# A change to a kernel

A Trainium2 kernel in Tile. Each change is traced through the code before it is run; then its result is given, and at the end why.

## The inputs

From the reference program:

~~~python
D_MODEL = 2048
BATCH = 1
SEQ = 256
DEPTH = 2
N_MIXERS = 2
N_SSD_LAYERS = (DEPTH + 1) // 2
N_DSA_LAYERS = DEPTH // 2
DN_ALPHA = (2.0 * DEPTH) ** 0.25
DN_BETA = (8.0 * DEPTH) ** -0.25
LN_EPS = 1e-5
RMS_EPS = 1e-6
SSD_EXPAND = 2
SSD_D_INNER = SSD_EXPAND * D_MODEL
SSD_HEAD_DIM = 64
SSD_N_HEADS = SSD_D_INNER // SSD_HEAD_DIM
SSD_N_GROUPS = 8
SSD_HEADS_PER_GROUP = SSD_N_HEADS // SSD_N_GROUPS
SSD_D_STATE = 128
SSD_D_CONV = 4
SSD_CHUNK = 256
SSD_CONV_DIM = SSD_D_INNER + 2 * SSD_N_GROUPS * SSD_D_STATE
SSD_IN_DIM = SSD_D_INNER + SSD_CONV_DIM + SSD_N_HEADS
SSD_NORM_GROUP = SSD_D_INNER // SSD_N_GROUPS
DSA_N_HEADS = 32
DSA_HEAD_DIM = 128
DSA_WIDTH = DSA_N_HEADS * DSA_HEAD_DIM
DSA_Q_RANK = 512
DSA_KV_RANK = 256
IDX_N_HEADS = 16
IDX_HEAD_DIM = 64
IDX_TOPK = 256
Q_BLOCK = 128
DSA_IN_DIM = DSA_Q_RANK + DSA_KV_RANK + IDX_HEAD_DIM + IDX_N_HEADS + DSA_WIDTH
kernel_name = 'hybrid_ssd_dsa_deepnorm'
~~~

The reference program's inputs, by name, type and shape:

~~~text
x: float32 [1, 256, 2048]
ssd_w_in: float32 [1, 2048, 10304]
ssd_conv_w: float32 [1, 4, 6144]
ssd_conv_b: float32 [1, 6144]
ssd_dt_bias: float32 [1, 64]
ssd_a_log: float32 [1, 64]
ssd_d_skip: float32 [1, 64]
ssd_norm_g: float32 [1, 4096]
ssd_w_out: float32 [1, 4096, 2048]
dsa_w_in: float32 [1, 2048, 4944]
dsa_q_norm_g: float32 [1, 512]
dsa_kv_norm_g: float32 [1, 256]
dsa_w_uq: float32 [1, 512, 4096]
dsa_w_uk: float32 [1, 32, 256, 128]
dsa_w_uv: float32 [1, 32, 256, 128]
dsa_w_idx_q: float32 [1, 512, 1024]
dsa_w_out: float32 [1, 4096, 2048]
ln_g: float32 [2, 2048]
ln_b: float32 [2, 2048]
~~~

## The kernel

This version passes the check below. Parts that the changes do not touch are left out, as marked.

~~~python
import math
from contextlib import ExitStack
import concourse.bass as bass
import concourse.tile as tile
from concourse import mybir
from concourse.masks import make_identity
from concourse._compat import with_exitstack
F32 = mybir.dt.float32
F32R = mybir.dt.float32r
I32 = mybir.dt.int32
AF = mybir.ActivationFunctionType
ALU = mybir.AluOpType
PSUM = bass.MemoryType.PSUM
P = 128
T = 256
D = 2048
KT = D // P
NG = 8
NH1 = 64
NH2 = 32
NIX = 16
ALPHA = 4.0 ** 0.25
LN_EPS = 1e-5
RMS_EPS = 1e-6
ATT_SCALE = 128.0 ** -0.5
BIG = 1.5e38
GONE = -3.4e38
MAGIC = 1597463007.0
# ... lines 29 to 32 left out
PC_CONV = 0
PC_NORM = 240
PC_SKIP = 272
PC_LNG = 304
PC_LNB = 320
PC_QG = 336
PC_KVG = 340
PC_N = 342
RAW = 3
SPLIT = 4
EARLY = 4
class Unit:
    def __init__(self, src, width, pe):
        self.src, self.width, self.pe = src, width, pe
class Stream:
    def __init__(self, nc, wraw, whi, wlo):
        self.nc, self.wraw, self.whi, self.wlo = nc, wraw, whi, wlo
        self.units, self.starts, self.active = [], {}, []
        self.raws, self.parts = {}, {}
        self.pos = self.ready = 0
        self.limit = 1 << 30
    def add(self, src, width, pe):
        self.units.append(Unit(src, width, pe))
        return len(self.units) - 1
    def side(self, i, gen):
        self.starts.setdefault(i, []).append(gen)
    def load(self, i):
        if i < len(self.units):
            u = self.units[i]
            r = self.wraw.tile([P, 1024], F32, tag="raw", name=f"raw{i}")
            self.nc.sync.dma_start(r[:, :u.width], u.src)
            self.raws[i] = r
    def convert(self, i, eng):
        if i < len(self.units):
            w = self.units[i].width
            r = self.raws.pop(i)
            h = self.whi.tile([P, 1024], F32R, tag="hi", name=f"hi{i}")
            l = self.wlo.tile([P, 1024], F32R, tag="lo", name=f"lo{i}")
            self.nc.scalar.activation(h[:, :w], r[:, :w], AF.Copy)
            eng.tensor_sub(l[:, :w], r[:, :w], h[:, :w].bitcast(F32))
            self.parts[i] = (h, l)
        self.load(i + RAW)
    def convert_to(self, end, eng=None):
        while self.ready < min(end, self.limit):
            self.convert(self.ready, eng or self.nc.vector)
            self.ready += 1
    def run(self, end):
        while self.pos < end:
            i = self.pos
            self.convert_to(i + SPLIT)
            self.units[i].pe(*self.parts.pop(i))
            self.active += [fn(*a) for fn, *a in self.starts.pop(i, [])]
            self.active = [g for g in self.active if next(g, self) is not self]
            self.pos += 1
    def drain(self):
        for g in self.active:
            for _ in g:
                pass
        self.active = []
@with_exitstack
def trunk_kernel(ctx: ExitStack, tc: tile.TileContext, x, xt, w1, wdt, dtp, prm, wo1,
# ... lines 94 to 96 left out
    cpool = ctx.enter_context(tc.tile_pool(name="cpool", bufs=1))
    big = ctx.enter_context(tc.tile_pool(name="big", bufs=1))
    wraw = ctx.enter_context(tc.tile_pool(name="wraw", bufs=RAW))
    whi = ctx.enter_context(tc.tile_pool(name="whi", bufs=SPLIT))
    wlo = ctx.enter_context(tc.tile_pool(name="wlo", bufs=SPLIT))
    dram = ctx.enter_context(tc.tile_pool(name="dram", bufs=1, space=bass.MemoryType.DRAM))
    p_acc = ctx.enter_context(tc.tile_pool(name="p_acc", bufs=3, space=PSUM))
    p_y = ctx.enter_context(tc.tile_pool(name="p_y", bufs=2, space=PSUM))
    p_m = ctx.enter_context(tc.tile_pool(name="p_m", bufs=2, space=PSUM))
    p_s = ctx.enter_context(tc.tile_pool(name="p_s", bufs=1, space=PSUM))
    st = Stream(nc, wraw, whi, wlo)
    v = nc.vector
    def acc_tile(name):
        return p_acc.tile([P, 512], F32, tag="acc", name=name)
    def y_tile(name):
        return p_y.tile([P, 512], F32, tag="y", name=name)
    def m_tile(name):
        return p_m.tile([P, 512], F32, tag="m", name=name)
    def s_tile(name):
        return p_s.tile([P, 512], F32, tag="s", name=name)
    xT = big.tile([P, KT, 2 * T], F32R, tag="A", name="xT")
    scr = big.tile([P, 8192], F32, tag="C", name="scr")
    xr = scr[:, 0:4096].rearrange("p (k t) -> p k t", k=KT)
    w_dt = scr[:, 4096:5120].rearrange("p (k c) -> p k c", k=KT)
    par = cpool.tile([P, PC_N], F32, tag="par", name="par")
    dtb = cpool.tile([NH1, 2], F32, tag="dtb", name="dtb")
    nc.sync.dma_start(xr[:, 0:2, :], xt[:, 0:2, :])
    nc.gpsimd.dma_start(w_dt, wdt)
    nc.sync.dma_start(xr[:, 2:6, :], xt[:, 2:6, :])
    nc.gpsimd.dma_start(xr[:, 6:11, :], xt[:, 6:11, :])
    nc.sync.dma_start(xr[:, 11:16, :], xt[:, 11:16, :])
    nc.gpsimd.dma_start(dtb, dtp)
    nc.gpsimd.dma_start(par, prm)
    ident = cpool.tile([P, P], F32, tag="ident", name="ident")
    make_identity(nc, ident)
    cmask = cpool.tile([P, 384], F32, tag="cmask", name="cmask")
    nc.gpsimd.memset(cmask, 1.0)
    for a, w in ((0, 256), (256, 128)):
        nc.gpsimd.affine_select(out=cmask[:, a:a + w], in_=cmask[:, a:a + w], pattern=[[1, w]],
                                compare_op=ALU.is_ge, fill=0.0, base=0, channel_multiplier=-1)
    sel = cpool.tile([P, 2, 64], F32, tag="sel", name="sel")
    nc.gpsimd.memset(sel, 0.0)
    rowsel = cpool.tile([P, 2, P], F32, tag="rowsel", name="rowsel")
    nc.gpsimd.memset(rowsel, 1.0)
    rstdz = [cpool.tile([P, T], F32, tag=f"rstdz{k}", name=f"rstdz{k}") for k in range(2)]
    for k in range(2):
        nc.gpsimd.memset(sel[:, k, k:k + 1], 1.0 / 512.0)
        nc.gpsimd.affine_select(out=rowsel[:, k, :], in_=rowsel[:, k, :], pattern=[[0, P]],
                                compare_op=ALU.is_equal, fill=0.0, base=-k, channel_multiplier=1)
        nc.gpsimd.memset(rstdz[k], 0.0)
    convh = cpool.tile([P, 240], F32, tag="convh", name="convh")
    yg = [big.tile([P, KT, 2 * T], F32R, tag="B", name="yg0"), None]
    def rsqrt(pool, dst, val, n, w, tag):
        t = pool.tile([n, w], F32, tag=tag, name=tag)
        v.tensor_scalar(t.bitcast(I32), val.bitcast(I32), 1, None, op0=ALU.logical_shift_right)
        v.tensor_scalar(dst.bitcast(I32), t.bitcast(I32), -1, MAGIC, op0=ALU.mult, op1=ALU.add)
        for k in range(3):
            v.tensor_mul(t, dst, dst)
            v.scalar_tensor_tensor(t, t, -0.5, val, op0=ALU.mult, op1=ALU.mult)
            v.scalar_tensor_tensor(dst, t, 1.5, dst, op0=ALU.add, op1=ALU.mult)
            yield
    def rsqrt1(dst, val, t):
        v.tensor_scalar(t.bitcast(I32), val.bitcast(I32), 1, None, op0=ALU.logical_shift_right)
        v.tensor_scalar(dst.bitcast(I32), t.bitcast(I32), -1, MAGIC1, op0=ALU.mult, op1=ALU.add)
        for a in (A0, A1, A2):
            v.tensor_scalar(t, dst, dst, val, op0=ALU.mult, op1=ALU.mult)
            v.scalar_tensor_tensor(dst, t, -3.0 * a * a, dst, op0=ALU.add, op1=ALU.mult)
    def now(gen):
        for _ in gen:
            pass
    ssd = ExitStack()
    sp1 = ssd.enter_context(tc.tile_pool(name="sp1", bufs=1))
    sp2 = ssd.enter_context(tc.tile_pool(name="sp2", bufs=2))
    sp3 = ssd.enter_context(tc.tile_pool(name="sp3", bufs=3))
    acs_d = dram.tile([NH1, T], F32, tag="acs_d", name="acs_d")
    dtk = sp1.tile([P, 2, NH1], F32, tag="dtk", name="dtk")
    ask = sp1.tile([P, 2, NH1], F32, tag="ask", name="ask")
    p_dt = y_tile("p_dt")
    def small(k, n=T):
        return scr[0:NH1, 5120 + T * k:5120 + T * k + n]
    def dt_steps():
        x0, e, s, z, q, dtT, acs = (small(k) for k in range(7))
        an = small(7, 1)
        nc.scalar.activation(x0, p_dt[0:NH1, 0:T], AF.Identity, bias=dtb[:, 0:1])
        nc.scalar.activation(an, dtb[:, 1:2], AF.Exp)
        v.scalar_tensor_tensor(e, x0, -1.0, x0, op0=ALU.mult, op1=ALU.min)
        v.tensor_scalar_mul(an, an, -1.0)
        nc.scalar.activation(e, e, AF.Exp)
        v.tensor_scalar_add(s, e, 2.0)
        v.reciprocal(z, s)
# ... lines 187 to 191 left out
        for c in (15, 13, 11, 9, 7, 5, 3):
            v.scalar_tensor_tensor(q, q, 1.0 / c, z, op0=ALU.add, op1=ALU.mult)
            if c in (11, 5):
                yield
        yield
        v.scalar_tensor_tensor(q, q, 1.0, s, op0=ALU.add, op1=ALU.mult)
        v.tensor_scalar_max(x0, x0, 0.0)
        v.scalar_tensor_tensor(dtT, q, 2.0, x0, op0=ALU.mult, op1=ALU.add)
        v.tensor_scalar_mul(x0, dtT, an)
        v.tensor_tensor_scan(acs, x0, x0, 0.0, ALU.add, ALU.bypass)
        nc.gpsimd.dma_start(acs_d, acs)
        yield
        yield
        pt = m_tile("p_dtt")
        for k, src in enumerate((dtT, acs)):
            for h in range(2):
                o = k * 128 + h * 64
                nc.tensor.transpose(pt[:, o:o + 64], src[:, h * P:(h + 1) * P],
                                    ident[0:NH1, 0:NH1])
        yield
        v.tensor_copy(dtk.rearrange("p a b -> p (a b)"), pt[:, 0:128])
        v.tensor_copy(ask.rearrange("p a b -> p (a b)"), pt[:, 128:256])
        yield
        yg[1] = big.tile([P, KT, 2 * T], F32R, tag="C", name="yg1")
        yield
    def stream_w(half, cell, name):
        def pe(h, l):
            if half == 0:
                cell["ps"] = acc_tile(name)
            ps, src = cell["ps"][:, 0:T], cell["x"][0]
            for k in range(8):
                kt = half * 8 + k
                hk, lk = h[:, k * P:(k + 1) * P], l[:, k * P:(k + 1) * P]
                xh, xl = src[:, kt, 0:T], src[:, kt, T:2 * T]
                nc.tensor.matmul(ps, hk, xh, start=(kt == 0), stop=False)
                nc.tensor.matmul(ps, hk, xl, start=False, stop=False)
                nc.tensor.matmul(ps, lk, xh, start=False, stop=(kt == 15))
        return pe
    G = [dict() for _ in range(NG)]
    MS = {}
    def conv_steps(g, kind, ci, cc, cell):
        ps = cell["ps"]
        acc = sp3.tile([P, T], F32, tag="cacc", name=f"ca{cc}")
        rw = sp3.tile([P, T], F32, tag="craw", name=f"cr{cc}")
        def w(k):
            return convh[:, cc * 5 + k:cc * 5 + k + 1]
        nc.scalar.activation(acc, ps[:, 0:T], AF.Identity, scale=w(3), bias=w(4))
        nc.scalar.activation(rw, ps[:, 0:T], AF.Copy)
        yield
        for k in (2, 1, 0):
            d = 3 - k
            v.scalar_tensor_tensor(acc[:, d:], rw[:, :T - d], w(k), acc[:, d:],
                                   op0=ALU.mult, op1=ALU.add)
        yield
        nc.scalar.activation(rw, acc, AF.Tanh)
        yield
        if kind == "x":
            dst = sp2.tile([P, T], F32, tag="xs", name=f"xs{g}_{ci}", bufs=13)
        else:
            dst = sp1.tile([P, T], F32, tag=kind, name=f"{kind}{g}")
        v.scalar_tensor_tensor(dst, rw, 1.0, acc, op0=ALU.add, op1=ALU.mult)
        G[g][(kind, ci)] = dst
        yield
    def z_steps(g, ci, cell):
        ps = cell["ps"]
        th = sp3.tile([P, T], F32, tag="craw", name=f"zt{g}_{ci}")
        nc.scalar.activation(th, ps[:, 0:T], AF.Tanh, scale=0.5)
        yield
        zs = sp2.tile([P, T], F32, tag="zs", name=f"zs{g}_{ci}", bufs=4)
        v.scalar_tensor_tensor(zs, th, 1.0, ps[:, 0:T], op0=ALU.add, op1=ALU.mult)
        G[g][("z", ci)] = zs
        yield
    def cb_steps(g):
        pm = m_tile(f"cb{g}")
        b, c = G[g][("B", 0)], G[g][("C", 0)]
        nc.tensor.matmul(pm[:, 0:256], b[:, 0:P], c, start=True, stop=True)
        nc.tensor.matmul(pm[:, 256:384], b[:, P:T], c[:, P:T], start=True, stop=True)
        yield
        cm = sp2.tile([P, 384], F32, tag="cbm", name=f"cbm{g}")
        v.tensor_mul(cm, pm[:, 0:384], cmask)
        G[g]["cbm"] = cm
        yield
    def abc_steps(g, c):
        h = g * 8 + 2 * c
        a = sp3.tile([P, 2, T], F32, tag="abc", name=f"abc{h}")
        nc.gpsimd.dma_start(a, acs_d[h:h + 2, :].rearrange("(o h) t -> o h t", o=1)
                            .broadcast_to([P, 2, T]))
        G[g][("abc", c)] = a
        yield
    def m_steps(g, c):
        a = G[g].pop(("abc", c))
        es = []
        for k in range(2):
            hh = g * 8 + 2 * c + k
            e = sp3.tile([P, 384], F32, tag="E", name=f"E{hh}")
            v.tensor_scalar(e[:, 0:256], a[:, k, :], ask[:, 0, hh:hh + 1], 0.0,
                            op0=ALU.subtract, op1=ALU.min)
            v.tensor_scalar(e[:, 256:384], a[:, k, P:T], ask[:, 1, hh:hh + 1], 0.0,
                            op0=ALU.subtract, op1=ALU.min)
            es.append(e)
        yield
        for e in es:
            nc.scalar.activation(e, e, AF.Exp)
        yield
        ms = []
        for k, e in enumerate(es):
            hh = g * 8 + 2 * c + k
            m = sp2.tile([P, 384], F32, tag="M", name=f"M{hh}", bufs=4)
            cm = G[g]["cbm"]
            for s, a, b in ((0, 0, 256), (1, 256, 384)):
                v.scalar_tensor_tensor(m[:, a:b], e[:, a:b], dtk[:, s, hh:hh + 1], cm[:, a:b],
                                       op0=ALU.mult, op1=ALU.mult)
            ms.append(m)
        G[g][("M", c)] = ms
        yield
    def xst_steps(g, half):
        xsT = sp3.tile([P, 2, 2, P], F32, tag="xsT", name=f"xsT{g}_{half}")
        pm = m_tile(f"pxs{g}_{half}")
        for c in (0, 1):
            for s in (0, 1):
                o = (2 * c + s) * P
                nc.tensor.transpose(pm[:, o:o + P],
                                    G[g][("x", 2 * half + c)][:, s * P:(s + 1) * P], ident)
        yield
        nc.scalar.activation(xsT.rearrange("p c s k -> p (c s k)"), pm, AF.Copy)
        G[g][("xsT", half)] = xsT
        yield
    def y_steps(g, c):
        ms = G[g].pop(("M", c))
        py = y_tile(f"y{g}_{c}")
        xsT = G[g][("xsT", c // 2)]
        for s in (0, 1):
            ws = slice(s * 256, 256 + s * 128)
            for k in (0, 1):
                ks = slice(64 * k, 64 * k + 64)
                nc.tensor.matmul(py[ks, s * P:T], xsT[:, c % 2, s, ks], ms[k][:, ws],
                                 start=(s == 0), stop=(s == 1), skip_group_check=True)
        yield
        vt = G[g][("x", c)]
        j = PC_SKIP + g * 4 + c
        v.scalar_tensor_tensor(vt, vt, par[:, j:j + 1], py[:, 0:T], op0=ALU.mult, op1=ALU.add)
        v.tensor_mul(vt, vt, G[g].pop(("z", c)))
        yield
        sq = sp1.tile([P, T], F32, tag="sq", name=f"sq{g}_{c}")
        nc.scalar.activation(sq, vt, AF.Square)
        yield
        yield
        b, k = divmod(g, 2)
        if k == 0 and c == 0:
            MS[b] = s_tile(f"ms{b}")
        nc.tensor.matmul(MS[b][0:64, 0:T], sel[:, k, :], sq,
                         start=(k == 0 and c == 0), stop=(k == 1 and c == 3))
        yield
    def norm_steps(b):
        rs = rstdz[b % 2]
        ms = sp1.tile([2, T], F32, tag="msv", name=f"msv{b}")
        v.tensor_scalar_add(ms, MS[b][0:2, 0:T], 4.0 * RMS_EPS)
        yield from rsqrt(sp1, rs[0:2, :], ms, 2, T, "rq")
        yield
        yield
        pr = m_tile(f"rb{b}")
        for k in (0, 1):
            nc.tensor.matmul(pr[:, k * T:(k + 1) * T], rowsel[:, k, :], rs, start=True, stop=True)
        yield
        rb = sp1.tile([P, 512], F32, tag="rb", name=f"rbs{b}")
        nc.scalar.activation(rb, pr, AF.Copy)
        yield
        fts = {}
        for c in range(10):
            if c > 1:
                cc = 8 * b + c - 2
                dst = yg[cc // 16][:, cc % 16, :]
                v.tensor_sub(dst[:, T:2 * T], fts.pop(c - 2), dst[:, 0:T].bitcast(F32))
            if 0 < c < 9:
                cc = 8 * b + c - 1
                nc.scalar.activation(yg[cc // 16][:, cc % 16, 0:T], fts[c - 1], AF.Copy)
            if c < 8:
                g, cc = 2 * b + c // 4, 8 * b + c
                ft = fts[c] = sp3.tile([P, T], F32, tag="yf", name=f"yf{cc}")
                v.scalar_tensor_tensor(ft, G[g].pop(("x", c % 4)),
                                       par[:, PC_NORM + cc:PC_NORM + cc + 1],
                                       rb[:, (c // 4) * T:(c // 4 + 1) * T],
                                       op0=ALU.mult, op1=ALU.mult)
            yield
    xcell = [xT]
    for g in range(NG):
        for kind, n in (("B", 1), ("C", 1), ("x", 4), ("z", 4)):
            for ci in range(n):
                cell = {"x": xcell}
                for half in range(2):
                    k = len(st.units)
                    i = st.add(w1[k], 1024, stream_w(half, cell, f"acc{k}"))
                if kind == "z":
                    st.side(i, (z_steps, g, ci, cell))
                else:
                    cc = {"x": g * 4 + ci, "B": 32 + g, "C": 40 + g}[kind]
                    st.side(i, (conv_steps, g, kind, ci, cc, cell))
    n_ssd = len(st.units)
    def out_proj(arr, act, name, evac, lead, tail):
        cells = [{} for _ in range(4)]
        def mm(n, kb, h, l, half):
            ps = cells[n]["ps"][half]
            for k in range(2):
                kk = kb * 2 + k
                a = act[kk // 16][:, kk % 16, :]
                ah = a[:, half * P:(half + 1) * P]
                al = a[:, T + half * P:T + (half + 1) * P]
                hs, ls = h[:, k * 512:(k + 1) * 512], l[:, k * 512:(k + 1) * 512]
                nc.tensor.matmul(ps, ah, hs, start=(kk == 0), stop=False)
                nc.tensor.matmul(ps, ah, ls, start=False, stop=False)
                nc.tensor.matmul(ps, al, hs, start=False, stop=(kk == 31))
        held = []
        def unit(n, kb):
            def pe(h, l):
                if kb == 0:
                    mk = (acc_tile, y_tile)[n % 2]
                    cells[n]["ps"] = [mk(f"{name}{n}_{j}") for j in range(2)]
                mm(n, kb, h, l, 0)
                if n == 3 and kb >= 12:
                    held.append((n, kb, h, l))
                    if kb == 15:
                        tail(cells[n], held, mm)
                else:
                    mm(n, kb, h, l, 1)
            i = st.add(arr[n * 16 + kb], 1024, pe)
            if kb == 15 and n < 3:
                for half in range(2):
# ... lines 419 to 428 left out
    L = {}
    def residual(n, half, cell):
        cs = slice(n * 512, (n + 1) * 512)
        rr = L["r"][:, half, cs]
        v.scalar_tensor_tensor(rr, L["x"][:, half, cs], ALPHA, cell["ps"][half],
                               op0=ALU.mult, op1=ALU.add)
        v.bn_stats(L["st"][:, half, n, :], rr)
        yield
# ... lines 437 to 440 left out
    for g in range(NG):
        u = 20 * g
        gap = 5 if g < 7 else 2
        st.side(u + 9, (cb_steps, g))
        st.side(u + 13, (xst_steps, g, 0))
# ... lines 446 to 454 left out
    for a, b in ((0, 2), (2, 6), (6, 11), (11, 16)):
        nc.scalar.activation(xT[:, a:b, 0:T], xr[:, a:b, :], AF.Copy)
        v.tensor_sub(xT[:, a:b, T:2 * T], xr[:, a:b, :], xT[:, a:b, 0:T].bitcast(F32))
    for kt in range(KT):
        nc.tensor.matmul(p_dt[0:NH1, 0:T], w_dt[:, kt, :], xr[:, kt, :],
                         start=(kt == 0), stop=(kt == KT - 1))
    v.tensor_scalar_mul(convh, par[:, PC_CONV:PC_CONV + 240], 0.5)
    st.run(n_ssd + 27)
    ssd.close()
    d1 = ctx.enter_context(tc.tile_pool(name="d1", bufs=1))
    d2 = ctx.enter_context(tc.tile_pool(name="d2", bufs=2))
    rx = big.tile([P, 4, D], F32, tag="A", name="rx")
    L["r"], L["x"] = rx[:, 0:2, :], rx[:, 2:4, :]
    L["st"] = d1.tile([P, 2, 4, 6], F32, tag="st", name="st1")
    for n in range(2):
        cs = slice(n * 1024, (n + 1) * 1024)
        nc.gpsimd.dma_start(L["x"][:, :, cs], x[:, cs].rearrange("(h p) c -> p h c", p=P))
    x1_d = dram.tile([P, 2, D], F32, tag="x1_d", name="x1_d")
    def ln_stats(half):
        mv, rs, ve, t = (d1.tile([P, k], F32, tag=f"{t}{half}", name=f"{t}{half}")
                         for t, k in (("mv", 2), ("rs", 1), ("ve", 1), ("t", 1)))
        v.bn_aggr(mv, L["st"][:, half].rearrange("p a b -> p (a b)"))
        v.tensor_scalar_add(ve, mv[:, 1:2], LN_EPS)
        rsqrt1(rs, ve, t)
        return mv, rs
    X1 = []
    def stream_tok(kb, width, cell, name, held=None):
        def mm(kb, h, l, half):
            ps = cell["ps"][half][:, 0:width]
            for k in range(2):
                kt = kb * 2 + k
                ah = X1[0][:, kt, half * P:(half + 1) * P]
                al = X1[0][:, kt, T + half * P:T + (half + 1) * P]
                hs, ls = h[:, k * width:(k + 1) * width], l[:, k * width:(k + 1) * width]
                nc.tensor.matmul(ps, ah, hs, start=(kt == 0), stop=False)
                nc.tensor.matmul(ps, ah, ls, start=False, stop=False)
                nc.tensor.matmul(ps, al, hs, start=False, stop=(kt == 15))
        def pe(h, l):
            if kb == 0:
                cell["ps"] = [acc_tile(f"{name}{j}") for j in range(2)]
            mm(kb, h, l, 0)
            if held is None:
                mm(kb, h, l, 1)
                return
            held.append((kb, h, l))
            if len(held) == EARLY:
                L["second_half"](0)
                for a in held:
                    mm(*a, 1)
                L["second_half"](1)
        return pe
    GT = {}
    def gate_steps(h, cell):
        ps = cell["ps"]
        th = d2.tile([P, T], F32, tag="og", name=f"gth{h}", bufs=3)
        nc.scalar.activation(th, ps[:, 0:T], AF.Tanh, scale=0.5)
        yield
        g = d2.tile([P, T], F32, tag="gate", name=f"gate{h}", bufs=12)
        v.scalar_tensor_tensor(g, th, 1.0, ps[:, 0:T], op0=ALU.add, op1=ALU.mult)
        GT[h] = g
        yield
    def add_gate(h):
        cell = {"x": xcell}
        for half in range(2):
            i = st.add(wg[h * 2 + half], 1024, stream_w(half, cell, f"g{h}"))
        st.side(i, (gate_steps, h, cell))
    A = {}
    def lat_norm(cell, width, g0, nt, name, dst):
        bs = d1.tile([P, 2, 6], F32, tag=name + "b", name=name + "b")
        mv = d1.tile([P, 2, 2], F32, tag=name + "m", name=name + "m")
        ss = d1.tile([P, 2], F32, tag=name + "s", name=name + "s")
        rs = d1.tile([P, 2], F32, tag=name + "r", name=name + "r")
        ps, tok, dst = cell["ps"], A[name], A[dst]
        for half in range(2):
            nc.scalar.activation(tok[:, half, :], ps[half][:, 0:tok.shape[2]], AF.Copy)
            v.bn_stats(bs[:, half], ps[half][:, 0:width])
        yield
        for half in range(2):
            v.bn_aggr(mv[:, half, :], bs[:, half])
        v.tensor_mul(ss, mv[:, :, 0], mv[:, :, 0])
        v.scalar_tensor_tensor(ss, ss, RMS_EPS, mv[:, :, 1], op0=ALU.add, op1=ALU.add)
        now(rsqrt(d1, rs, ss, P, 2, "sq"))
        for half in range(2):
            v.tensor_scalar_mul(tok[:, half, 0:width], tok[:, half, 0:width], rs[:, half:half + 1])
        yield
        yield
        for q in range(nt // 2):
            pm = m_tile(f"{name}t{q}")
            for k in range(2):
                for half in range(2):
                    o = k * T + half * P
                    c = (2 * q + k) * P
                    nc.tensor.transpose(pm[:, o:o + P], tok[:, half, c:c + P], ident)
            yield
            for k in range(2):
                kt = 2 * q + k
                gs = par[:, g0 + kt:g0 + kt + 1]
                hi, lo = dst[:, kt, 0:T], dst[:, kt, T:2 * T]
                nc.scalar.activation(hi, pm[:, k * T:(k + 1) * T], AF.Copy, scale=gs)
                v.scalar_tensor_tensor(lo, pm[:, k * T:(k + 1) * T], gs, hi.bitcast(F32),
                                       op0=ALU.mult, op1=ALU.subtract)
            yield
    def kidx_steps(cell):
# ... lines 558 to 563 left out
        yield
        pm = m_tile("kdt")
        for half in range(2):
            nc.tensor.transpose(pm[:, half * P:(half + 1) * P], kd[:, half, :], ident)
        yield
        for k in range(2):
            ks = slice(64 * k, 64 * k + 64)
            v.tensor_copy(A["kp"][ks, k, :], pm[ks, 0:T])
        yield
    cells = {"kv": {}, "q": {}}
    held = []
    for kb in range(8):
        i = st.add(wcq[kb], 1024, stream_tok(kb, 512, cells["q"], "qp",
                                             held if kb < EARLY else None))
    st.side(i, (lat_norm, cells["q"], 512, PC_QG, 4, "q", "cqT"))
    for kb in range(8):
        i = st.add(wkv[kb], 672, stream_tok(kb, 336, cells["kv"], "kvp"))
    st.side(i, (lat_norm, cells["kv"], 256, PC_KVG, 2, "kv", "ckvT"))
    st.side(i, (kidx_steps, cells["kv"]))
    gates = iter(range(NH2))
    for _ in range(3):
        add_gate(next(gates))
    def idx_pe(q, cell):
        def pe(h, l):
            cell["ps"] = acc_tile(f"ix{q}")
            for k in range(2):
                ps = cell["ps"][:, k * T:(k + 1) * T]
                for kt in range(4):
                    o = (k * 4 + kt) * P
                    nc.tensor.matmul(ps, h[:, o:o + P], cqT[:, kt, 0:T], start=(kt == 0), stop=False)
                    nc.tensor.matmul(ps, h[:, o:o + P], cqT[:, kt, T:2 * T], start=False, stop=False)
                    nc.tensor.matmul(ps, l[:, o:o + P], cqT[:, kt, 0:T], start=False, stop=(kt == 3))
        return pe
    def idx_steps(q, cell):
        qx = A["qx"][:, q]
        nc.scalar.activation(qx.rearrange("p a b -> p (a b)"), cell["ps"], AF.Copy)
        yield
        yield
# ... lines 602 to 604 left out
        for k in range(2):
            c = 2 * q + k
            pa = y_tile(f"sa{c}")
            pb = m_tile(f"sb{c}")
            nc.tensor.matmul(pa, qx[:, k, P:T], kp.rearrange("p a b -> p (a b)"),
                             start=True, stop=True)
            nc.tensor.matmul(pb[:, 0:T], qx[:, k, 0:P], kp[:, :, 0:P], start=True, stop=True)
            ra, rb = A["ra"][:, k], A["rb"][:, k]
            yield
            nc.scalar.activation(ra, pa, AF.Relu)
            nc.scalar.activation(rb, pb[:, 0:T], AF.Relu)
            for j in range(2):
                hd = 2 * c + j
                v.scalar_tensor_tensor(sc[:, 128:384], ra[:, j * T:(j + 1) * T],
                                       wi[:, 1, hd:hd + 1], sc[:, 128:384],
                                       op0=ALU.mult, op1=ALU.add)
                v.scalar_tensor_tensor(sc[:, 0:128], rb[:, j * P:(j + 1) * P],
                                       wi[:, 0, hd:hd + 1], sc[:, 0:128],
                                       op0=ALU.mult, op1=ALU.add)
        yield
    def top_steps():
        sc = A["sc"]
        for k in range(8):
            for j, (a, b) in enumerate(((0, 128), (128, 384))):
                m8 = d2.tile([P, 8], F32, tag=f"m8{j}", name=f"m8_{k}_{j}")
                v.max(m8, sc[:, a:b])
                v.match_replace(sc[:, a:b], m8, sc[:, a:b], GONE)
            if k % 2:
                yield
        v.tensor_scalar(mb, sc, -3.2e38, -BIG, op0=ALU.is_gt, op1=ALU.mult)
        v.tensor_add(mb, mb, A["cb"])
        yield
    for q in range(4):
        cell = {}
        i = st.add(wix[q], 1024, idx_pe(q, cell))
        st.side(i, (idx_steps, q, cell))
    st.side(i + 5, (top_steps,))
    for _ in range(3):
        add_gate(next(gates))
    PR = {}
    def pair_a(p):
        def pe(h, l):
            pk, pv = acc_tile(f"k{p}"), acc_tile(f"v{p}")
            for k in range(2):
                ps = pk[:, k * T:(k + 1) * T]
                for ct in range(2):
                    o = ct * 256 + k * P
                    nc.tensor.matmul(ps, h[:, o:o + P], ckvT[:, ct, 0:T], start=(ct == 0), stop=False)
                    nc.tensor.matmul(ps, h[:, o:o + P], ckvT[:, ct, T:2 * T], start=False, stop=False)
                    nc.tensor.matmul(ps, l[:, o:o + P], ckvT[:, ct, 0:T], start=False, stop=(ct == 1))
            for s in range(2):
                ps = pv[:, s * T:(s + 1) * T]
                for ct in range(2):
                    o = 512 + ct * 256
                    ch = ckvT[:, ct, s * P:(s + 1) * P]
                    cl = ckvT[:, ct, T + s * P:T + (s + 1) * P]
                    nc.tensor.matmul(ps, ch, h[:, o:o + T], start=(ct == 0), stop=False)
                    nc.tensor.matmul(ps, ch, l[:, o:o + T], start=False, stop=False)
                    nc.tensor.matmul(ps, cl, h[:, o:o + T], start=False, stop=(ct == 1))
            PR[p] = {"pk": pk, "pv": pv}
        return pe
    def pair_b(p):
        def pe(h, l):
            pq = acc_tile(f"q{p}")
            for k in range(2):
                ps = pq[:, k * T:(k + 1) * T]
                for kt in range(4):
                    o = (k * 4 + kt) * P
                    nc.tensor.matmul(ps, h[:, o:o + P], cqT[:, kt, 0:T], start=(kt == 0), stop=False)
                    nc.tensor.matmul(ps, h[:, o:o + P], cqT[:, kt, T:2 * T], start=False, stop=False)
                    nc.tensor.matmul(ps, l[:, o:o + P], cqT[:, kt, 0:T], start=False, stop=(kt == 3))
            PR[p]["pq"] = pq
        return pe
    def evac_steps(p, names):
        for nm in names:
            t = d2.tile([P, 2, T], F32, tag="h" + nm, name=f"h{nm}{p}", bufs=3)
            nc.scalar.activation(t.rearrange("p a b -> p (a b)"), PR[p]["p" + nm], AF.Copy)
            PR[p][nm] = t
        yield
    def head_steps(h):
        p, k = divmod(h, 2)
        qT, kT, vv = PR[p]["q"][:, k, :], PR[p]["k"][:, k, :], PR[p]["v"]
        pl = y_tile(f"lg{h}")
        nc.tensor.matmul(pl[:, 0:128], qT[:, 0:P], kT[:, 0:P], start=True, stop=True)
        nc.tensor.matmul(pl[:, 128:384], qT[:, P:T], kT, start=True, stop=True)
        yield
        lg = d2.tile([P, 384], F32, tag="lg", name=f"lgs{h}")
        mx = d2.tile([P, 2], F32, tag="mx", name=f"mx{h}")
        sm = d2.tile([P, 2], F32, tag="sm", name=f"sm{h}")
        rn = d2.tile([P, 2], F32, tag="rn", name=f"rn{h}")
        parts = ((0, 0, 128), (1, 128, 384))
        for j, a, b in parts:
            v.tensor_tensor_reduce(out=lg[:, a:b], in0=pl[:, a:b], in1=mb[:, a:b],
                                   scale=-ATT_SCALE, scalar=3.0e38, op0=ALU.add, op1=ALU.min,
                                   accum_out=mx[:, j:j + 1])
        yield
        for j, a, b in parts:
            nc.scalar.activation(lg[:, a:b], lg[:, a:b], AF.Exp, scale=-1.0,
                                 bias=mx[:, j:j + 1], accum_out=sm[:, j:j + 1])
        yield
        v.reciprocal(rn, sm)
        for j, a, b in parts:
            v.tensor_scalar(lg[:, a:b], lg[:, a:b], rn[:, j:j + 1], 0.5,
                            op0=ALU.mult, op1=ALU.mult)
        yield
        yield
        pt = m_tile(f"pt{h}")
        for a in (0, 128, 256):
            nc.tensor.transpose(pt[:, a:a + 128], lg[:, a:a + 128], ident)
        yield
        prT = d2.tile([P, 384], F32, tag="prT", name=f"prT{h}")
        nc.scalar.activation(prT, pt[:, 0:384], AF.Copy)
        yield
        yield
        po = y_tile(f"o{h}")
        nc.tensor.matmul(po[:, 0:T], vv[:, 0, k * P:(k + 1) * P], prT[:, 0:256],
                         start=True, stop=False)
        nc.tensor.matmul(po[:, P:T], vv[:, 1, k * P:(k + 1) * P], prT[:, 256:384],
                         start=False, stop=True)
        yield
        og = d2.tile([P, T], F32, tag="og", name=f"og{h}", bufs=3)
        v.tensor_mul(og, po[:, 0:T], GT.pop(h))
        if h == 0:
            OG.append(big.tile([P, KT, 2 * T], F32R, tag="A", name="og0"))
        if h == 16:
            OG.append(big.tile([P, KT, 2 * T], F32R, tag="C", name="og1"))
        dst = OG[h // 16][:, h % 16, :]
# ... lines 732 to 736 left out
    OG = []
    left = NH2 - 6
    for p in range(NH2 // 2):
        src = wab[2 * p]
# ... lines 741 to 747 left out
        for _ in range(n):
            add_gate(next(gates))
    n_heads = len(st.units)
    def residual2(n, half, cell):
        cs = slice(n * 512, (n + 1) * 512)
        rr = L["r"][:, half, cs]
        v.scalar_tensor_tensor(rr, rr, ALPHA, cell["ps"][half], op0=ALU.mult, op1=ALU.add)
        v.bn_stats(L["st"][:, half, n, :], rr)
        yield
    out_proj(wo2, OG, "o2_", residual2, 13, lambda *a: L["tail2"](*a))
    pts = {}
    def normed(half):
        mv, rs = ln_stats(half)
        for n in range(4):
            s = L["r"][:, half, n * 512:(n + 1) * 512]
            v.tensor_scalar(s, s, mv[:, 0:1], rs, op0=ALU.subtract, op1=ALU.mult)
    def turn(half, q):
        pts[half, q] = pm = (m_tile, m_tile, s_tile, y_tile)[q](f"x1t{half}{q}")
        for j in range(4):
            kt = 4 * q + j
            nc.tensor.transpose(pm[:, j * P:(j + 1) * P], L["r"][:, half, kt * P:(kt + 1) * P],
                                ident)
    def put(half, q):
        t = d2.tile([P, 4, P], F32, tag="hv", name=f"x1f{half}{q}", bufs=3)
        for j in range(4):
            kt = 4 * q + j
            gs, bs = (par[:, c + kt:c + kt + 1] for c in (PC_LNG, PC_LNB))
            nc.scalar.activation(t[:, j, :], pts[half, q][:, j * P:(j + 1) * P], AF.Identity,
                                 scale=gs, bias=bs)
        hi, lo = (X1[0][:, 4 * q:4 * q + 4, o + half * P:o + (half + 1) * P] for o in (0, T))
        v.tensor_copy(hi, t)
        v.tensor_sub(lo, t, hi.bitcast(F32))
    def tail1(cell, held, mm):
        now(residual(3, 0, cell))
        normed(0)
        X1.append(big.tile([P, KT, 2 * T], F32R, tag="B", name="x1T"))
# ... lines 784 to 802 left out
    def second_half(k):
        if k == 0:
            for q in range(4):
                turn(1, q)
        for q in range(2 * k, 2 * k + 2):
            put(1, q)
        st.limit = 1 << 30
# ... lines 810 to 812 left out
    sC = big.tile([P, 8192], F32, tag="C", name="sC")
    o = [0]
    def area(*shape):
        n = math.prod(shape)
        t = sC[:, o[0]:o[0] + n]
        o[0] += n
        if len(shape) == 2:
            t = t.rearrange("p (a b) -> p a b", a=shape[0])
        elif len(shape) == 3:
            t = t.rearrange("p (a b c) -> p a b c", a=shape[0], b=shape[1])
        return t
# ... lines 824 to 826 left out
    ckvT = d1.tile([P, 2, 2 * T], F32R, tag="ckvT", name="ckvT")
    cqT = d1.tile([P, 4, 2 * T], F32R, tag="cqT", name="cqT")
    A.update(ckvT=ckvT, cqT=cqT)
    mb = d1.tile([P, 384], F32, tag="mb", name="mb")
# ... lines 831 to 833 left out
        nc.gpsimd.affine_select(out=A["cb"][:, a:a + w], in_=A["cb"][:, a:a + w],
                                pattern=[[-1, w]], compare_op=ALU.is_ge, fill=-BIG, base=b,
                                channel_multiplier=1)
    nc.gpsimd.tensor_copy(A["sc"], A["cb"])
    st.run(n_o1 + EARLY)
    for n in range(4):
        cs = slice(n * 512, (n + 1) * 512)
        gb = [d2.tile([P, 512], F32, tag=t, name=f"gb{n}_{t}", bufs=3) for t in ("hk", "hq")]
        for k in range(2):
            nc.gpsimd.dma_start(gb[k], lnr[k:k + 1, cs].broadcast_to([P, 512]))
        for half in range(2):
# ... lines 845 to 848 left out
    def last(cell, held, mm):
        def stats(half):
            now(residual2(3, half, cell))
            mv, rs = ln_stats(half)
            nm = d1.tile([P, 1], F32, tag=f"nm{half}", name=f"nm{half}")
            v.scalar_tensor_tensor(nm, mv[:, 0:1], -1.0, rs, op0=ALU.mult, op1=ALU.mult)
            return mv, rs, nm
        def finish(half, n, on_v, mv, rs, nm):
            cs = slice(n * 512, (n + 1) * 512)
            s = L["r"][:, half, cs]
            if on_v:
                v.scalar_tensor_tensor(s, s, mv[:, 0:1], gbf[:, 0, cs],
                                       op0=ALU.subtract, op1=ALU.mult)
                v.scalar_tensor_tensor(s, s, rs, gbf[:, 1, cs], op0=ALU.mult, op1=ALU.add)
            else:
                nc.scalar.activation(s, s, AF.Identity, scale=rs, bias=nm)
                nc.gpsimd.tensor_mul(s, s, gbf[:, 0, cs])
                nc.gpsimd.tensor_add(s, s, gbf[:, 1, cs])
            nc.sync.dma_start(out[half * P:(half + 1) * P, cs], s)
# ... lines 868 to 880 left out
    fin = big.tile([P, 4, D], F32, tag="B", name="fin")
# ... lines 882 to 888 left out
    def blocks(w, cols):
        k, n = w.shape
        w = w.reshape(k // 256, 2, P, n // cols, cols).transpose(3, 0, 2, 1, 4)
        return w.reshape(-1, P, 2 * cols)
    def columns(w):
        n = w.shape[1]
        return w.reshape(2, 8, P, n // P, P).transpose(3, 0, 2, 1, 4).reshape(-1, P, 1024)
    def chan(a):
        a = a.reshape((-1, P) + a.shape[1:])
        return np.swapaxes(a, 0, 1).reshape(P, -1)
# ... lines 899 to 911 left out
    def pairs(w, nk):
        return w.reshape(nk, P, 16, 256).transpose(2, 1, 0, 3)
# ... lines 914 to 933 left out
def kernel(**inputs):
# ... lines 935 to 941 left out
    for name, a in _arrays({k: _np.asarray(a) for k, a in inputs.items()}).items():
        a = _np.ascontiguousarray(a)
        arrays[f"in_{name}_dram"] = a
        args.append(nc.dram_tensor(f"in_{name}_dram", a.shape, _mybir.dt.from_np(a.dtype), kind="ExternalInput").ap())
    args.append(nc.dram_tensor("out_0_dram", (T, D), _mybir.dt.float32, kind="ExternalOutput").ap())
# ... lines 947 to 951 left out
~~~

## The check

Each version is built for the chip and then run in the instruction-level simulator with its race detector on. The run must end, and the outputs must be finite and agree with the reference within bounds. A version can fail by a data race, a semaphore race, a deadlock, NaN or inf, wrong values, a read of memory that it has not written, or a refusal by the build. The simulator fills memory that was never written with NaN and refuses most reads of bytes that still belong to an earlier tile. Tile gives a tile its slot at its first write; tiles of one tag take their slots in the order in which the code first writes them, while other ready work may be reordered; a deadlock over slots is found when the kernel is built.

## Change 1, to the kernel above

~~~diff
--- before.py
+++ after.py
@@ -40,6 +40,7 @@
 PC_N = 342
 RAW = 3
 SPLIT = 4
+ON_ACT = 1
 EARLY = 4
 class Unit:
     def __init__(self, src, width, pe):
@@ -136,14 +137,8 @@
                                 compare_op=ALU.is_ge, fill=0.0, base=0, channel_multiplier=-1)
     sel = cpool.tile([P, 2, 64], F32, tag="sel", name="sel")
     nc.gpsimd.memset(sel, 0.0)
-    rowsel = cpool.tile([P, 2, P], F32, tag="rowsel", name="rowsel")
-    nc.gpsimd.memset(rowsel, 1.0)
-    rstdz = [cpool.tile([P, T], F32, tag=f"rstdz{k}", name=f"rstdz{k}") for k in range(2)]
     for k in range(2):
         nc.gpsimd.memset(sel[:, k, k:k + 1], 1.0 / 512.0)
-        nc.gpsimd.affine_select(out=rowsel[:, k, :], in_=rowsel[:, k, :], pattern=[[0, P]],
-                                compare_op=ALU.is_equal, fill=0.0, base=-k, channel_multiplier=1)
-        nc.gpsimd.memset(rstdz[k], 0.0)
     convh = cpool.tile([P, 240], F32, tag="convh", name="convh")
     yg = [big.tile([P, KT, 2 * T], F32R, tag="B", name="yg0"), None]
     def rsqrt(pool, dst, val, n, w, tag):
@@ -154,7 +149,6 @@
             v.tensor_mul(t, dst, dst)
             v.scalar_tensor_tensor(t, t, -0.5, val, op0=ALU.mult, op1=ALU.mult)
             v.scalar_tensor_tensor(dst, t, 1.5, dst, op0=ALU.add, op1=ALU.mult)
-            yield
     def rsqrt1(dst, val, t):
         v.tensor_scalar(t.bitcast(I32), val.bitcast(I32), 1, None, op0=ALU.logical_shift_right)
         v.tensor_scalar(dst.bitcast(I32), t.bitcast(I32), -1, MAGIC1, op0=ALU.mult, op1=ALU.add)
@@ -214,19 +208,23 @@
         yield
         yg[1] = big.tile([P, KT, 2 * T], F32R, tag="C", name="yg1")
         yield
+    def mm3(ps, hk, lk, both, first, last):
+        nc.tensor.matmul(ps, hk, both, start=first, stop=False, skip_group_check=True)
+        nc.tensor.matmul(ps[:, 0:T], lk, both[:, 0:T], start=False, stop=last,
+                         skip_group_check=True)
     def stream_w(half, cell, name):
         def pe(h, l):
             if half == 0:
                 cell["ps"] = acc_tile(name)
-            ps, src = cell["ps"][:, 0:T], cell["x"][0]
             for k in range(8):
-                kt = half * 8 + k
-                hk, lk = h[:, k * P:(k + 1) * P], l[:, k * P:(k + 1) * P]
-                xh, xl = src[:, kt, 0:T], src[:, kt, T:2 * T]
-                nc.tensor.matmul(ps, hk, xh, start=(kt == 0), stop=False)
-                nc.tensor.matmul(ps, hk, xl, start=False, stop=False)
-                nc.tensor.matmul(ps, lk, xh, start=False, stop=(kt == 15))
+                kt, ks = half * 8 + k, slice(k * P, (k + 1) * P)
+                mm3(cell["ps"], h[:, ks], l[:, ks], cell["x"][0][:, kt, :], kt == 0, kt == 15)
         return pe
+    def halves(dst, ps):
+        nc.scalar.activation(dst, ps[:, T:2 * T], AF.Copy)
+        yield
+        v.tensor_add(dst, ps[:, 0:T], dst)
+        yield
     G = [dict() for _ in range(NG)]
     MS = {}
     def conv_steps(g, kind, ci, cc, cell):
@@ -235,8 +233,8 @@
         rw = sp3.tile([P, T], F32, tag="craw", name=f"cr{cc}")
         def w(k):
             return convh[:, cc * 5 + k:cc * 5 + k + 1]
-        nc.scalar.activation(acc, ps[:, 0:T], AF.Identity, scale=w(3), bias=w(4))
-        nc.scalar.activation(rw, ps[:, 0:T], AF.Copy)
+        yield from halves(rw, ps)
+        nc.scalar.activation(acc, rw, AF.Identity, scale=w(3), bias=w(4))
         yield
         for k in (2, 1, 0):
             d = 3 - k
@@ -254,11 +252,12 @@
         yield
     def z_steps(g, ci, cell):
         ps = cell["ps"]
+        zs = sp2.tile([P, T], F32, tag="zs", name=f"zs{g}_{ci}", bufs=4)
+        yield from halves(zs, ps)
         th = sp3.tile([P, T], F32, tag="craw", name=f"zt{g}_{ci}")
-        nc.scalar.activation(th, ps[:, 0:T], AF.Tanh, scale=0.5)
-        yield
-        zs = sp2.tile([P, T], F32, tag="zs", name=f"zs{g}_{ci}", bufs=4)
-        v.scalar_tensor_tensor(zs, th, 1.0, ps[:, 0:T], op0=ALU.add, op1=ALU.mult)
+        nc.scalar.activation(th, zs, AF.Tanh, scale=0.5)
+        yield
+        v.scalar_tensor_tensor(zs, th, 1.0, zs, op0=ALU.add, op1=ALU.mult)
         G[g][("z", ci)] = zs
         yield
     def cb_steps(g):
@@ -284,23 +283,23 @@
         for k in range(2):
             hh = g * 8 + 2 * c + k
             e = sp3.tile([P, 384], F32, tag="E", name=f"E{hh}")
-            v.tensor_scalar(e[:, 0:256], a[:, k, :], ask[:, 0, hh:hh + 1], 0.0,
-                            op0=ALU.subtract, op1=ALU.min)
-            v.tensor_scalar(e[:, 256:384], a[:, k, P:T], ask[:, 1, hh:hh + 1], 0.0,
-                            op0=ALU.subtract, op1=ALU.min)
+            for s, o in ((0, 0), (1, 256)):
+                src, dst = a[:, k, s * P:T], e[:, o:o + T - s * P]
+                if k < ON_ACT:
+                    nc.scalar.activation(dst, src, AF.Relu, scale=-1.0, bias=ask[:, s, hh:hh + 1])
+                else:
+                    v.tensor_scalar(dst, src, ask[:, s, hh:hh + 1], 0.0,
+                                    op0=ALU.subtract, op1=ALU.min)
             es.append(e)
         yield
-        for e in es:
-            nc.scalar.activation(e, e, AF.Exp)
+        for k, e in enumerate(es):
+            nc.scalar.activation(e, e, AF.Exp, scale=-1.0 if k < ON_ACT else 1.0)
         yield
         ms = []
         for k, e in enumerate(es):
             hh = g * 8 + 2 * c + k
             m = sp2.tile([P, 384], F32, tag="M", name=f"M{hh}", bufs=4)
-            cm = G[g]["cbm"]
-            for s, a, b in ((0, 0, 256), (1, 256, 384)):
-                v.scalar_tensor_tensor(m[:, a:b], e[:, a:b], dtk[:, s, hh:hh + 1], cm[:, a:b],
-                                       op0=ALU.mult, op1=ALU.mult)
+            v.tensor_mul(m, e, G[g]["cbm"])
             ms.append(m)
         G[g][("M", c)] = ms
         yield
@@ -309,11 +308,14 @@
         pm = m_tile(f"pxs{g}_{half}")
         for c in (0, 1):
             for s in (0, 1):
-                o = (2 * c + s) * P
+                o = (2 * s + c) * P
                 nc.tensor.transpose(pm[:, o:o + P],
                                     G[g][("x", 2 * half + c)][:, s * P:(s + 1) * P], ident)
         yield
-        nc.scalar.activation(xsT.rearrange("p c s k -> p (c s k)"), pm, AF.Copy)
+        h0 = g * 8 + 4 * half
+        v.tensor_mul(xsT.rearrange("p s c (k q) -> p s (c k) q", k=2),
+                     pm.rearrange("p (s h q) -> p s h q", s=2, h=4),
+                     dtk[:, :, h0:h0 + 4].unsqueeze(3).broadcast_to([P, 2, 4, 64]))
         G[g][("xsT", half)] = xsT
         yield
     def y_steps(g, c):
@@ -324,7 +326,7 @@
             ws = slice(s * 256, 256 + s * 128)
             for k in (0, 1):
                 ks = slice(64 * k, 64 * k + 64)
-                nc.tensor.matmul(py[ks, s * P:T], xsT[:, c % 2, s, ks], ms[k][:, ws],
+                nc.tensor.matmul(py[ks, s * P:T], xsT[:, s, c % 2, ks], ms[k][:, ws],
                                  start=(s == 0), stop=(s == 1), skip_group_check=True)
         yield
         vt = G[g][("x", c)]
@@ -343,18 +345,23 @@
                          start=(k == 0 and c == 0), stop=(k == 1 and c == 3))
         yield
     def norm_steps(b):
-        rs = rstdz[b % 2]
-        ms = sp1.tile([2, T], F32, tag="msv", name=f"msv{b}")
-        v.tensor_scalar_add(ms, MS[b][0:2, 0:T], 4.0 * RMS_EPS)
-        yield from rsqrt(sp1, rs[0:2, :], ms, 2, T, "rq")
-        yield
-        yield
-        pr = m_tile(f"rb{b}")
-        for k in (0, 1):
-            nc.tensor.matmul(pr[:, k * T:(k + 1) * T], rowsel[:, k, :], rs, start=True, stop=True)
-        yield
-        rb = sp1.tile([P, 512], F32, tag="rb", name=f"rbs{b}")
-        nc.scalar.activation(rb, pr, AF.Copy)
+        ms = sp1.tile([2, T], F32, tag="ms", name=f"msv{b}")
+        nc.scalar.activation(ms, MS[b][0:2, 0:T], AF.Copy)
+        md, rd = (dram.tile([2, T], F32, tag=t, name=f"{t}{b}") for t in ("ms_d", "rs_d"))
+        nc.gpsimd.dma_start(md, ms)
+        col = sp1.tile([P, 4], F32, tag="col", name=f"col{b}")
+        rcl = sp1.tile([P, 4], F32, tag="rcl", name=f"rcl{b}")
+        nc.gpsimd.dma_start(col, md.rearrange("g (q j) -> (g q) j", j=4))
+        yield
+        yield
+        yield
+        v.tensor_scalar_add(col, col, 4.0 * RMS_EPS)
+        rsqrt(sp1, rcl, col, P, 4, "rq")
+        nc.gpsimd.dma_start(rd.rearrange("g (q j) -> (g q) j", j=4), rcl)
+        rb = sp1.tile([P, 2, T], F32, tag="rb", name=f"rbs{b}")
+        nc.gpsimd.dma_start(rb, rd.rearrange("(o g) t -> o g t", o=1).broadcast_to([P, 2, T]))
+        yield
+        yield
         yield
         fts = {}
         for c in range(10):
@@ -370,9 +377,10 @@
                 ft = fts[c] = sp3.tile([P, T], F32, tag="yf", name=f"yf{cc}")
                 v.scalar_tensor_tensor(ft, G[g].pop(("x", c % 4)),
                                        par[:, PC_NORM + cc:PC_NORM + cc + 1],
-                                       rb[:, (c // 4) * T:(c // 4 + 1) * T],
-                                       op0=ALU.mult, op1=ALU.mult)
+                                       rb[:, c // 4, :], op0=ALU.mult, op1=ALU.mult)
             yield
+            if b < 3:
+                yield
     xcell = [xT]
     for g in range(NG):
         for kind, n in (("B", 1), ("C", 1), ("x", 4), ("z", 4)):
@@ -506,11 +514,12 @@
     GT = {}
     def gate_steps(h, cell):
         ps = cell["ps"]
+        g = d2.tile([P, T], F32, tag="gate", name=f"gate{h}", bufs=12)
+        yield from halves(g, ps)
         th = d2.tile([P, T], F32, tag="og", name=f"gth{h}", bufs=3)
-        nc.scalar.activation(th, ps[:, 0:T], AF.Tanh, scale=0.5)
-        yield
-        g = d2.tile([P, T], F32, tag="gate", name=f"gate{h}", bufs=12)
-        v.scalar_tensor_tensor(g, th, 1.0, ps[:, 0:T], op0=ALU.add, op1=ALU.mult)
+        nc.scalar.activation(th, g, AF.Tanh, scale=0.5)
+        yield
+        v.scalar_tensor_tensor(g, th, 1.0, g, op0=ALU.add, op1=ALU.mult)
         GT[h] = g
         yield
     def add_gate(h):
@@ -533,7 +542,7 @@
             v.bn_aggr(mv[:, half, :], bs[:, half])
         v.tensor_mul(ss, mv[:, :, 0], mv[:, :, 0])
         v.scalar_tensor_tensor(ss, ss, RMS_EPS, mv[:, :, 1], op0=ALU.add, op1=ALU.add)
-        now(rsqrt(d1, rs, ss, P, 2, "sq"))
+        rsqrt(d1, rs, ss, P, 2, "sq")
         for half in range(2):
             v.tensor_scalar_mul(tok[:, half, 0:width], tok[:, half, 0:width], rs[:, half:half + 1])
         yield
~~~

### Trace

1. The hunks, in order.
 - `ON_ACT = 1`: a new constant.
 - Constants: `rowsel` and the two `rstdz` tiles leave cpool.
 - `rsqrt`: its `yield` goes, so it becomes a plain function.
 - `mm3`, `stream_w`, `halves`: the accumulator now spans 512 columns of one bank, with both halves summed on evacuation.
 - `conv_steps`, `z_steps`, `gate_steps`: evacuate through `halves`. Tags craw, cacc, zs, gate and og.
 - `m_steps`: head k=0 goes to ACT with Relu, and dt leaves M.
 - `xst_steps`, `y_steps`: xsT becomes [s, c, kq] and is scaled by dtk.
 - `norm_steps`: a DRAM round trip through `ms_d` and `rs_d`; new tiles `col`, `rcl`; `rb` is [P,2,T]; extra yields for b<3.
 - `lat_norm`: a plain `rsqrt` call.

2. `mm3`. For kt=0: `matmul(ps, hk, both, start=first...)`. `both` is `src[:, kt, :]`, 512 F32R columns, and ps is [P,512] F32, exactly one 2 KiB bank. Columns 0:256 receive hk·xh and 256:512 receive hk·xl. Then lk·xh is added to `ps[:, 0:T]` with start=False. Is a term lost to a bit clear? `start` is true only at kt=0, on the full-width matmul issued first. The Trainium skill's PSUM page says that this clears the bits of the whole bank and that writes set them per column, so every later write accumulates, kt=7, 8 and 15 included. Columns T:2T never see `stop=True`, but the same page states that `last_mm` has no observable effect, and `skip_group_check=True` is set. The sum is the former three products.

3. `halves`. ACT copies `ps[:, T:2*T]` to dst; one unit later DVE does `tensor_add(dst, ps[:, 0:T], dst)`. DVE takes one PSUM input, which is legal. Do ACT and DVE collide in the bank? The add also reads the dst that ACT wrote, so it waits on that copy. Bank reuse: p_acc has 3 slots, a cell spans two units, and the last read is one unit after the last matmul, so the third cell ahead finds the slot free.

4. Generator timing in `conv_steps`. Steps are now 0 copy, 1 add, 2 Identity, 3 taps, 4 Tanh, 5 dst and G: two units later than before. Does a consumer look up a missing key? For group g at u=20g, C ends its units at u+3, so G is set at u+8; `st.side(u + 9, (cb_steps, g))` follows. x1 ends at u+7 and is set at u+12; `st.side(u + 13, (xst_steps, g, 0))` follows. Both fit by one unit. The times for `xst_steps` half 1, `m_steps`, `y_steps` and `norm_steps` are in left-out lines; no guess is made.

5. Slots of those tags. rw (craw, 3) lives from step 0 to step 5, and convs start every two units. At unit i, convs i, i-2 and i-4 hold one each, and i-6 finished at i-1. Three suffice. cacc is first written at step 2, so it lives shorter than rw. In `z_steps`, th takes craw at step 2 and drops it at step 3: for z0 at u+15, when x3 (u+11 to u+16) is the main other holder. At the group border z3 takes th at u+21, ahead of B's rw in the active list. No shortage there.

6. zs (4) is written one unit earlier and its key set two units later, at u+16+2c. Reuse by group g+1 is at u+33+2c. The release is in `y_steps`, whose start is unseen, so this stays a residual risk rather than a finding. `gate_steps` shifts likewise; gates are queued well ahead (six before the heads), and `GT.pop(h)` is late in `head_steps`.

7. `m_steps`. For k=0, ACT computes Relu(-a + ask) = max(ask-a, 0); the next Exp has scale -1.0, giving exp(min(a-ask, 0)), which matches the DVE form for k=1. For s=0, `src` is a[:,k,0:256] and dst e[:,0:256]; for s=1, a[:,k,128:256] and e[:,256:384], so all 384 columns are written. Bias is a [P,1] fp32 column. Relu and Exp share a table set by the ScalarE page. E has 3 slots; two are taken per call and dropped at step 2.

8. dt moved to xsT. y contracts over source tokens on partitions, so scaling M's rows by dt equals scaling xsT's rows. pm column is (2s+c)·128 + 64k + q, viewed as (s, h, q) with h=2c+k. dtk head is h0+2c+k with h0=8g+4·half, against the former hh = 8g+2(2·half+c)+k: equal. Output view "p s (c k) q" merges since c steps 128 and k steps 64. The y matmul reads `xsT[:, s, c % 2, ks]`, the new layout. The skip term uses the unscaled x, as required.

9. Legality of that multiply: PSUM in0, SBUF in1 with a zero step over 64, SBUF fp32 out, three free dims (2,4,64). A stride-0 read is harmless. `unsqueeze(3)` on an access pattern is new in the printed lines; its existence is not shown. Who writes dtk before unit 13? `dt_steps` copies it after roughly six printed yields; its start and a few lines are left out, but a start near unit 0 leaves room.

10. `norm_steps`, b=0. ACT copies MS rows 0:2 to ms (rows 0 and 1 are the even and odd group, by `sel[:, k, k:k+1]`). The DMA writes md [2,256]; then `col` reads "(g q) j", j=4: 2·64=128 partitions of 4, with g step 256 = 64·4, so the merge is valid. Is the DMA-to-DMA order safe on one queue? The DMA page says a queue does not order them; md is a tile from the `dram` pool, so Tile derives a semaphore wait from write to read. The same holds for rd, then rb. rd flat index 4p+j restores [g, t]. `rb[:, c // 4, :]` picks group 2b+c//4. col is filled on all 128 partitions before `tensor_scalar_add`, and rsqrt writes rcl fully.

11. Rate of the loop. It starts at step 6 instead of 7; iterations take two units for b<3, one for b=3. Can xs (13) run dry? Two groups hold 8, the next adds 4, and a 13th fits; after that one is needed per two units, and the doubled loop frees one per two units, starting before if `y_steps` starts near u+20. For b=3 the results appear one step earlier than before, so `out_proj` and `st.run(n_ssd + 27)` lose nothing from this loop.

12. Removed pieces. rowsel and rstdz have no other printed user. `rsqrt` is called plainly in both printed sites; left-out `kidx_steps` could still wrap it in `now`, unseen. ms, col, rcl and a small rq take the place of msv and a [2,T] rq while cpool shrinks, so space does not grow.

13. Weighing: arithmetic, layouts, PSUM flags, slots and DMA ordering all close in the printed code. The riskiest new access is `col`'s DMA read of md, closed by md being a tracked tile written by the DMA before it. What remains is unseen side times against the two-unit shift, and the `unsqueeze` call. The forecast is a pass.

Verdict before the run: it passes the check (chance of passing: 77 in 100).

### Result

The version passed the check.

## Why change 1 passed

A near version produced NaN or inf:

~~~text
NonfiniteError: dt.float32@abc6_819_set:[[512, 128], [1, 256]]_acted has 1 nonfinite elements, 0.0030517578125%
~~~

From that version to this one:

~~~diff
--- before.py
+++ after.py
@@ -41,4 +41,5 @@
 RAW = 3
 SPLIT = 4
+ON_ACT = 1
 EARLY = 4
 class Unit:
@@ -164,5 +165,5 @@
     acs_d = dram.tile([NH1, T], F32, tag="acs_d", name="acs_d")
     dtk = sp1.tile([P, 2, NH1], F32, tag="dtk", name="dtk")
-    nas = sp1.tile([P, 2, NH1], F32, tag="nas", name="nas")
+    ask = sp1.tile([P, 2, NH1], F32, tag="ask", name="ask")
     p_dt = y_tile("p_dt")
     def small(k, n=T):
@@ -204,5 +205,5 @@
         yield
         v.tensor_copy(dtk.rearrange("p a b -> p (a b)"), pt[:, 0:128])
-        v.tensor_scalar_mul(nas.rearrange("p a b -> p (a b)"), pt[:, 128:256], -1.0)
+        v.tensor_copy(ask.rearrange("p a b -> p (a b)"), pt[:, 128:256])
         yield
         yg[1] = big.tile([P, KT, 2 * T], F32R, tag="C", name="yg1")
@@ -283,7 +284,15 @@
             hh = g * 8 + 2 * c + k
             e = sp3.tile([P, 384], F32, tag="E", name=f"E{hh}")
-            nc.scalar.activation(e[:, 0:256], a[:, k, :], AF.Exp, bias=nas[:, 0, hh:hh + 1])
-            nc.scalar.activation(e[:, 256:384], a[:, k, P:T], AF.Exp, bias=nas[:, 1, hh:hh + 1])
+            for s, o in ((0, 0), (1, 256)):
+                src, dst = a[:, k, s * P:T], e[:, o:o + T - s * P]
+                if k < ON_ACT:
+                    nc.scalar.activation(dst, src, AF.Relu, scale=-1.0, bias=ask[:, s, hh:hh + 1])
+                else:
+                    v.tensor_scalar(dst, src, ask[:, s, hh:hh + 1], 0.0,
+                                    op0=ALU.subtract, op1=ALU.min)
             es.append(e)
+        yield
+        for k, e in enumerate(es):
+            nc.scalar.activation(e, e, AF.Exp, scale=-1.0 if k < ON_ACT else 1.0)
         yield
         ms = []
@@ -291,5 +300,5 @@
             hh = g * 8 + 2 * c + k
             m = sp2.tile([P, 384], F32, tag="M", name=f"M{hh}", bufs=4)
-            v.scalar_tensor_tensor(m, e, 1.0, G[g]["cbm"], op0=ALU.min, op1=ALU.mult)
+            v.tensor_mul(m, e, G[g]["cbm"])
             ms.append(m)
         G[g][("M", c)] = ms
~~~

The easy place to break is the exponent above the causal diagonal in `m_steps`. `acs` is a running sum of `dtT` times `an`, where `an` is a negated Exp, so it falls with time. For a target earlier than its source, a minus ask is therefore positive, and its Exp can overflow fp32.

The mask `cmask` zeroes those entries, but only after Exp. The version clamps before Exp: head k=0 by Relu with `scale=-1.0` and then Exp with `scale=-1.0`, head k=1 by `op1=ALU.min` with 0.0. Exp never sees a positive argument, and `v.tensor_mul(m, e, G[g]["cbm"])` multiplies finite values.

The near version ran Exp directly on `a[:, k, :]` with bias `nas` and clamped later, by `min` with 1.0 in the M line. Its message names `abc6`, the tile of heads 6 and 7 (g=0, c=3), over 128 partitions by 256 columns. One bad element of 32768 is the printed percentage. The 256-column width fits the first Exp; likely the element is source 127 at target 0, the widest gap in that block. The deciding rule, that a nonfinite activation result fails even if a later `min` would bound it, comes from the message and the check. What a chip would do with the later `min` is not run.

The trace in hindsight. Step 7 decided it: it derived exp(min(a-ask, 0)) for both heads, which is the needed clamp, but did not say that an unclamped Exp overflows above the diagonal. Step 13 ranked the read of `md` as riskiest; both versions share that read, and the near version's message does not concern it. The pass settles for the simulator the open doubts on `unsqueeze(3)`, on the unseen side times, on zs and xs slots, and on a left-out use of `rsqrt`. Steps 4, 6, 9, 11 and 12 rested partly on left-out lines, and said so.

To carry over. When a masked exponential is moved between engines, check that its argument is clamped before Exp; a mask or `min` after it comes too late for a check that flags nonfinite values on the way.
